# A change to a kernel

A Trainium2 kernel in Tile. Each change is traced through the code before it is run; then its result is given, and at the end why.

## The inputs

From the reference program:

~~~python
D_MODEL = 1024
BATCH = 1
SEQ = 512
DEPTH = 2
GRID_W = 64
CTX_LEN = 256
HEAD_DIM = 64
N_Q_HEADS = 8
N_KV_HEADS = 2
Q_PER_KV = N_Q_HEADS // N_KV_HEADS
ATTN_WIDTH = N_Q_HEADS * HEAD_DIM
KV_WIDTH = N_KV_HEADS * HEAD_DIM
WINDOW = 128
BLOCK = 128
ROPE_BASE = 10000.0
POOL_WINDOWS = (2, 4, 8, 16)
POOL_GROUP = 64
POOL_WIDTH = POOL_GROUP * len(POOL_WINDOWS)
CONV_WIDTH = 256
CONV_K = 31
N_BRANCH = 3
SPLIT_POOL = POOL_WIDTH
SPLIT_Q = SPLIT_POOL + ATTN_WIDTH
SPLIT_K = SPLIT_Q + KV_WIDTH
SPLIT_V = SPLIT_K + KV_WIDTH
SPLIT_CONV = SPLIT_V + 2 * CONV_WIDTH
IN_WIDTH = SPLIT_CONV + N_BRANCH * D_MODEL
D_FF = 4 * D_MODEL
ALPHA = (2 * DEPTH) ** 0.25
BETA = (8 * DEPTH) ** -0.25
LN_EPS = 1e-5
NEG = -1e30
kernel_name = "hybrid_pool_swa_conformer_deepnorm_dit"
_drawn_inputs = setup_inputs
def setup_inputs(seed: int = 0) -> dict:
    key = jax.random.key(seed)
    ks = jax.random.split(key, 32)
    f = jnp.float32
    D = D_MODEL
    def nrm(k, shape, s):
        return jax.random.normal(k, shape, f) * s
    return {
        "x": nrm(ks[0], (BATCH, SEQ, D), 1.0),
        "c": nrm(ks[1], (BATCH, D), 1.0),
        "ctx": nrm(ks[2], (BATCH, CTX_LEN, D), 1.0),
        "c_ctx": nrm(ks[3], (D,), 1.0),
        "w_mod": nrm(ks[4], (DEPTH, D, 6 * D), 0.5 * D ** -0.5),
        "b_mod": nrm(ks[5], (DEPTH, 6 * D), 0.02),
        "w_in": nrm(ks[6], (DEPTH, D, IN_WIDTH), D ** -0.5),
        "b_in": nrm(ks[7], (DEPTH, IN_WIDTH), 0.02),
        "pool_w": nrm(ks[8], (DEPTH, len(POOL_WINDOWS), POOL_GROUP, POOL_GROUP), POOL_GROUP ** -0.5),
        "pool_scale": 1.0 + nrm(ks[9], (DEPTH, POOL_WIDTH), 0.02),
        "w_pool_out": nrm(ks[10], (DEPTH, POOL_WIDTH, D), POOL_WIDTH ** -0.5),
        "attn_sink": nrm(ks[11], (DEPTH, N_Q_HEADS), 0.5),
        "w_attn_out": nrm(ks[12], (DEPTH, ATTN_WIDTH, D), ATTN_WIDTH ** -0.5),
        "conv_w": nrm(ks[13], (DEPTH, CONV_K, CONV_WIDTH), CONV_K ** -0.5),
        "conv_b": nrm(ks[14], (DEPTH, CONV_WIDTH), 0.02),
        "conv_ln_g": 1.0 + nrm(ks[15], (DEPTH, CONV_WIDTH), 0.02),
        "conv_ln_b": nrm(ks[16], (DEPTH, CONV_WIDTH), 0.02),
        "w_conv_out": nrm(ks[17], (DEPTH, CONV_WIDTH, D), CONV_WIDTH ** -0.5),
        "w_out": nrm(ks[18], (DEPTH, D, D), BETA * D ** -0.5),
        "ln1_g": 1.0 + nrm(ks[19], (DEPTH, D), 0.02),
        "ln1_b": nrm(ks[20], (DEPTH, D), 0.02),
        "w_mlp1": nrm(ks[21], (DEPTH, D, D_FF), D ** -0.5),
        "b_mlp1": nrm(ks[22], (DEPTH, D_FF), 0.02),
        "w_mlp2": nrm(ks[23], (DEPTH, D_FF, D), BETA * D_FF ** -0.5),
        "b_mlp2": nrm(ks[24], (DEPTH, D), 0.02),
        "ln2_g": 1.0 + nrm(ks[25], (DEPTH, D), 0.02),
        "ln2_b": nrm(ks[26], (DEPTH, D), 0.02),
    }
def setup_inputs(seed=0):
    import zlib
    import numpy as np
    out = dict(_drawn_inputs(seed))
    spreads = {}
    factors = {'ctx': 8.0,
     'c_ctx': 4.197,
     'b_mod': 3.352,
     'b_in': 8.0,
     'pool_scale': 8.0,
     'attn_sink': 8.0,
     'w_attn_out': 2.76,
     'conv_b': 8.0,
     'conv_ln_g': 8.0,
     'conv_ln_b': 8.0,
     'b_mlp1': 8.0,
     'b_mlp2': 8.0}
    for name, (base, spread) in spreads.items():
        noise = np.random.default_rng([zlib.crc32(name.encode()), seed]).standard_normal(out[name].shape)
        drawn = base * np.exp(spread * noise) if base else spread * noise
        out[name] = __import__('jax').numpy.asarray(drawn.astype(out[name].dtype))
    for name, factor in factors.items():
        out[name] = (out[name] * factor).astype(out[name].dtype)
    return out
~~~

## The kernel

This version passes the check below. Parts that the changes do not touch are left out, as marked.

~~~python
import heapq
from contextlib import ExitStack
import numpy as np
import concourse.bass as bass
import concourse.tile as tile
from concourse import mybir
from concourse._compat import with_exitstack
F32 = mybir.dt.float32
F32R = mybir.dt.float32r
AF = mybir.ActivationFunctionType
ALU = mybir.AluOpType
AX = mybir.AxisListType
PSUM = bass.MemoryType.PSUM
DRAM = bass.MemoryType.DRAM
P = 128
D = 1024
KD = D // P
TL, TC = 512, 256
TA = TL + TC
DEPTH = 2
NH, NKV, HD = 8, 2, 64
SCALE = HD ** -0.5
ALPHA = (2 * DEPTH) ** 0.25
EPS = 1e-5
NEG = -1e30
CK = 31
HALO = CK // 2
PADP = 8
RW = TL + 2 * PADP
RB = 5
NIN = 36
NF = 32
GRP = 4
NGRP = NF // GRP
NRING = 7
W_S = 3500
W_S3 = 12000
W_PT = 5000
W_CN = 10000
W_PV = 1800
NEXTRA = (4, 6)
W_CHAIN = ((51000, 33000, 45000, 45000, 45000, 45000),
           (30000, 42000, 30000, 30000),
           (35000, 35000, 35000, 35000, 80000, 60000))
ON_I0 = "G"
ON_I1 = "GV"
W_MOD = 13000
NST = 3
XTB = 6
WMB = 10
E_A = 100
E_B = 30
W_PP = 2800
W_PC = 0
MODV = (0, 2)
POST = 3
TAIL = 0
TAIL3 = 3
ON_L = "GV"
ON_C = "G"
MODVC = ()
W_VAL = 9000
EV_MOD = 3500
W_CONV0 = 145000
W_QR = 35000
W_PU = 10000
W_CT = 3000
EV_CONV = 2400
T_POOL, T_Q, T_K, T_V, T_A, T_B, T_G = 0, 2, 6, 7, 8, 10, 12
T_PRE = (T_A, T_B, T_A + 1, T_B + 1, T_POOL)
POOL_W = (2, 4, 8, 16)
SHUF = [(i + 16) % 32 for i in range(32)]
@with_exitstack
def backbone(ctx: ExitStack, tc: tile.TileContext, I: dict, out: bass.AP):
    nc = tc.nc
    V, S, G, T = nc.vector, nc.scalar, nc.gpsimd, nc.tensor
    cst = ctx.enter_context(tc.tile_pool(name="cst", bufs=1))
    ab = ctx.enter_context(tc.tile_pool(name="ab", bufs=1))
    dram = ctx.enter_context(tc.tile_pool(name="dram", bufs=1, space=DRAM))
    psa = ctx.enter_context(tc.tile_pool(name="psa", bufs=2, space=PSUM))
    cnt = {"n": 0}
    def uid(s):
        cnt["n"] += 1
        return f"{s}_{cnt['n']}"
    def bank(pool=None):
        return (pool or psa).tile([P, 512], F32, tag="ps", name=uid("ps"))
    def load(pool, ap, tag, **kw):
        t = pool.tile(list(ap.shape), F32, tag=tag, name=uid(tag), **kw)
        nc.sync.dma_start(out=t, in_=ap)
        return t
    ident = load(cst, I["ident"], "ident")
    idr = cst.tile([P, P], F32R, tag="idr", name="idr")
    V.tensor_copy(idr, ident)
    mhalf = cst.tile([P, 8], F32, tag="mhalf", name="mhalf")
    V.memset(mhalf, -0.5)
    unit = cst.tile([P, 2, 32], F32, tag="unit", name="unit")
# ... lines 97 to 99 left out
    sc = cst.tile([P, KD, 32], F32, tag="sc", name="sc")
    AB = [
        [ab.tile([P, KD, TA], F32R, tag=f"{n}{h}", name=f"act{n}{h}") for h in "hl"]
        for n in "ab"
    ]
    wp = ctx.enter_context(tc.tile_pool(name="wp", bufs=NRING))
    ring = {"n": 0, "lo": 0, "extra": None, "size": NRING, "on": "GGV", "early": 0}
    def raw():
        return wp.tile([P, 512], F32, tag="raw", name=uid("raw"), bufs=5)
    def weight_unit(ap):
        with tc.high_priority(ring["early"]):
            return weight_parts(ap)
    def weight_parts(ap):
        r = raw()
        nc.sync.dma_start(out=r, in_=ap)
        pool = wp if ring["n"] % ring["size"] < NRING else ring["extra"]
        ring["n"] += 1
        wh = pool.tile([P, 512], F32R, tag="wh", name=uid("wh"))
        wl = pool.tile([P, 512], F32R, tag="wl", name=uid("wl"))
        S.copy(wh, r)
        ring["lo"] += 1
        e = V if ring["on"][ring["lo"] % len(ring["on"])] == "V" else G
        e.tensor_tensor(out=wl, in0=r, in1=wh[:].bitcast(F32), op=ALU.subtract)
        return wh, wl
    def weight_a(ap):
        u = [weight_unit(ap[:, c:c + 512]) for c in range(0, ap.shape[1], 512)]
        def at(hl, k):
            return u[k // 4][hl][:, (k % 4) * P:(k % 4 + 1) * P]
        return at
    def mm_a_steps(w, x, ks, outs, w0=0, start=True, stop=True):
        for ps, sl in outs:
            for n, k in enumerate(ks):
                first, last = n == 0, n == len(ks) - 1
                for hl, xi in ((0, 0), (0, 1), (1, 0)):
                    T.matmul(ps, w(hl, w0 + n), x[xi][:, k, sl],
                             start=(start and first and hl == 0 and xi == 0),
                             stop=(stop and last and hl == 1))
                yield 3 * (sl.stop - sl.start)
    def mm_b_steps(ps, x, k0, n, tsl, w, cs=slice(0, 512)):
        for k in range(n):
            wh, wl = w[k][0][:, cs], w[k][1][:, cs]
            T.matmul(ps, x[0][:, k0 + k, tsl], wh, start=(k == 0), stop=False)
            T.matmul(ps, x[0][:, k0 + k, tsl], wl, start=False, stop=False)
            T.matmul(ps, x[1][:, k0 + k, tsl], wh, start=False, stop=(k == n - 1))
            yield 3 * (cs.stop - cs.start)
    modT = {}
    grow = {}
    def mod_steps(i, s, c0, n, chunk, psum=None, ps=None, row=None):
        q = n // 4
        ps = bank(psum) if ps is None else ps
        for k in range(KD):
            for j in range(4):
                if j == 0 or (j * q) % w.shape[-1] == 0:
                    w = chunk()
                    c = c0 + j * q
                    nc.sync.dma_start(out=w, in_=I["wmod"][i, s, k, :, c:c + w.shape[-1]])
                o = (j * q) % w.shape[-1]
                T.matmul(ps[32 * j:32 * j + 32, :q], sc[:, k, :], w[:, o:o + q],
                         start=(k == 0), stop=(k == KD - 1))
                if w.shape[-1] == q and j < 3:
                    yield
            yield
        mod_finish(i, s, c0, n, ps, row)
        yield
    def mod_sums_steps(i, s, chunk, psum):
        rows = 2 if i == 0 or s < 2 else 1
        acc = [chunk() for _ in range(rows)]
        for k in range(KD):
            w = chunk()
            nc.sync.dma_start(out=w, in_=I["wmod"][i, s, k])
            for r in range(rows):
                for h in range(2):
                    o, x = (t[:, h * 512:(h + 1) * 512] for t in (acc[r], w))
                    if k == 0:
                        V.tensor_scalar(out=o, in0=x, scalar1=sc[:, k, r:r + 1], scalar2=None, op0=ALU.mult)
                    else:
                        V.scalar_tensor_tensor(out=o, in0=x, scalar=sc[:, k, r:r + 1], in1=o,
                                               op0=ALU.mult, op1=ALU.add)
            yield
        ps = bank(psum)
        for r in range(rows):
            for j in range(4):
                T.matmul(ps[32 * j:32 * j + 32, :256], unit[:, r, :], acc[r][:, j * 256:(j + 1) * 256],
                         start=(r == 0), stop=(r == rows - 1))
        yield
        mod_finish(i, s, 0, D, ps, None)
        yield
    def mod_finish(i, s, c0, n, ps, row):
        q = n // 4
        if row is None:
            row = cst.tile([P, 256], F32, tag="row", name=uid("row"))
            nc.sync.dma_start(out=row, in_=I["bmod"][i, s])
        V.tensor_add(row, ps[:, :q], row)
        if s in (2, 5):
            V.tensor_scalar(out=row, in0=row, scalar1=(0.5 if s == 2 else 1.0) / ALPHA, scalar2=None,
                            op0=ALU.mult)
            d = dram.tile([2, D], F32, tag=f"g{i}{s}", name=uid("gd"))
            for j in range(4):
                nc.sync.dma_start(out=d[:, j * q:(j + 1) * q], in_=row[32 * j:32 * j + 2, :])
            grow[i, s] = d
        else:
# ... lines 201 to 203 left out
            if (i, s) not in modT:
                modT[i, s] = cst.tile([P, 2, KD], F32, tag=f"mT{i % 2}{s}", name=uid("mT"))
# ... lines 206 to 211 left out
    LS, CS = slice(0, TL), slice(TL, TA)
    def split(hi, lo, src, eh, el):
        if eh is S:
            S.copy(hi, src)
        else:
            eh.tensor_copy(hi, src)
        el.tensor_tensor(out=lo, in0=src, in1=hi.bitcast(F32), op=ALU.subtract)
    def stats(pool, n):
        return pool.tile([P, n, 6], F32, tag=f"st{n}", name=uid("st"), bufs=8 if n < 4 else 1)
    def ln_finish(pool, st, eps=EPS):
        mv = pool.tile([P, 2], F32, tag="mv", name=uid("mv"), bufs=6)
        V.bn_aggr(mv, st)
        rs = pool.tile([P, 3], F32, tag="rs", name=uid("rs"), bufs=6)
        V.tensor_scalar(out=rs[:, 0:1], in0=mv[:, 1:2], scalar1=eps, scalar2=None, op0=ALU.add)
        G.tensor_tensor(out=rs[:, 1:2], in0=rs[:, 0:1], in1=mhalf[:, 0:1], op=ALU.pow)
        V.scalar_tensor_tensor(out=rs[:, 2:3], in0=mv[:, 0:1], scalar=-1.0, in1=rs[:, 1:2],
                               op0=ALU.mult, op1=ALU.mult)
        return mv[:, 0:1], rs[:, 1:2], rs[:, 2:3]
    def ln_stats(pool, xt):
        st = stats(pool, 2)
        for h in range(2):
            V.bn_stats(st[:, h, :], xt[:, h * 512:(h + 1) * 512])
        return ln_finish(pool, st)
    def normalise(h, xt, nt, ln):
        mu, rs, nmr = ln
        if h == 0:
            V.tensor_scalar(out=nt, in0=xt, scalar1=mu, scalar2=rs, op0=ALU.subtract, op1=ALU.mult)
        else:
            S.activation(nt, xt, AF.Identity, bias=nmr, scale=rs)
    def modulate(pool, h, nt, i, s, st, dst, tt, onv):
        sh, scl = modT[i, s][:, st, :], modT[i, s + 1][:, st, :]
        ps = bank()
        for k in range(4):
            T.transpose(ps[:, k * P:(k + 1) * P], nt[:, k * P:(k + 1) * P], ident)
        hf = pool.tile([P, 4, P], F32, tag="hf", name=uid("hf"), bufs=2)
# ... lines 247 to 255 left out
        sl = (slice(None), slice(4 * h, 4 * h + 4), slice(tt * P, (tt + 1) * P))
        split(dst[0][sl], dst[1][sl], hf[:, :, :], S, G)
    def glu(pool, scratch, j, ps_a, ps_b, b_in, st):
        n = TL if st == 0 else TC
        sg = scratch("sgb")
        S.activation(sg[:, :n], ps_b, AF.Sigmoid, bias=b_in[:, T_B + j:T_B + j + 1])
        gl = pool.tile([P, n + 2 * HALO], F32, tag=f"gl{st}", name=uid("gl"), bufs=2)
        G.memset(gl[:, 0:HALO], 0.0)
        G.memset(gl[:, HALO + n:], 0.0)
        mid = gl[:, HALO:HALO + n]
        S.activation(mid, ps_a, AF.Identity, bias=b_in[:, T_A + j:T_A + j + 1])
        G.tensor_tensor(out=mid, in0=mid, in1=sg[:, :n], op=ALU.mult)
        return gl
    def conv_steps(pool, banks, cvec, gls, st, accs):
        n = TL if st == 0 else TC
        for j in range(2):
            gl, run = gls[j, st], banks(j)[:, :n]
            acc = pool.tile([P, n], F32, tag=f"ca{st}", name=uid("ca"), bufs=2)
# ... lines 274 to 315 left out
    def pool_branch(scratch, j, ps, b_in, inv, st, dst):
# ... lines 317 to 351 left out
        sl = (slice(None), 4 + j, slice(base, base + n))
        split(dst[0][sl], dst[1][sl], d[:, :], V, G)
    def rope(sh, qf, cs):
        V.stream_shuffle(out=sh, in_=qf[:, LS], mask=SHUF)
        G.tensor_tensor(out=sh, in0=sh, in1=cs[:, 1, :], op=ALU.mult)
        V.tensor_mul(qf[:, LS], qf[:, LS], cs[:, 0, :])
        V.tensor_add(qf[:, LS], qf[:, LS], sh)
    def softmax_pv(pp, pss, g, Pt, vtiles, negm, sums, V_, sink, dst, qsl):
        es = pp.tile([P, 4], F32, tag="es", name=uid("es"), bufs=2)
# ... lines 361 to 371 left out
        def transposes(ns):
            big = pss.tile([P, 1024], F32, tag="S", name=uid("pt"))
            for n in ns:
                pt = big[:, (n % 2) * 512:(n % 2 + 1) * 512]
                for a in range(4):
                    T.transpose(pt[:, a * P:(a + 1) * P], Pt[a][:, n * P:(n + 1) * P], ident)
                pts.append(pt)
# ... lines 379 to 381 left out
        for n0 in range(0, nt, 2):
# ... lines 383 to 385 left out
            for n in ns:
                ph = pp.tile([P, 512], F32R, tag="pth", name=uid("pth"), bufs=2)
                pl = pp.tile([P, 512], F32R, tag="ptl", name=uid("ptl"), bufs=2)
# ... lines 389 to 397 left out
        t1 = pp.tile([P, 512], F32R, tag="pth", name=uid("pth"), bufs=2)[0:64, :].bitcast(F32)
        t1 = t1.rearrange("p (a q) -> p a q", a=4)
        S.copy(t1, po[64:128, :].rearrange("p (a q) -> p a q", a=4))
        ot = pp.tile([P, 2, P], F32, tag="ot", name=uid("ot"), bufs=1)
# ... lines 402 to 404 left out
        sl = (slice(None), slice(4 + 2 * g, 6 + 2 * g), qsl)
        split(dst[0][sl], dst[1][sl], ot[:, :, :], V, G)
    def attn_ctx(pp, pss, g, nb, Q, KH, KL, V_, nsink, sink, dst):
        qsl = slice(TL + nb * P, TL + (nb + 1) * P)
        s = pss.tile([P, 1024], F32, tag="S", name=uid("S"))
# ... lines 410 to 414 left out
        negm = pp.tile([P, 4], F32, tag="ngm", name=uid("ngm"), bufs=3)
        mx = pp.tile([P, 4], F32, tag="mx", name=uid("mx"), bufs=3)
        V.tensor_reduce(out=mx, in_=s.rearrange("p (a k) -> p a k", a=4), axis=AX.X, op=ALU.max)
        V.scalar_tensor_tensor(out=negm, in0=mx, scalar=-SCALE, in1=nsink[:, 4 * g:4 * g + 4],
                               op0=ALU.mult, op1=ALU.min)
        sums = pp.tile([P, 4], F32, tag="sums", name=uid("sums"), bufs=3)
        Pt = []
        for a in range(4):
            p = pp.tile([P, 640], F32, tag="P", name=uid("P"), bufs=8)
# ... lines 424 to 428 left out
    def attn_lat(pp, pss, g, n, Q, KH, KL, V_, nsink, sink, dst, masks):
# ... lines 430 to 434 left out
        negm = pp.tile([P, 4], F32, tag="ngm", name=uid("ngm"), bufs=3)
        mx = pp.tile([P, 4], F32, tag="mx", name=uid("mx"), bufs=3)
        sums = pp.tile([P, 4], F32, tag="sums", name=uid("sums"), bufs=3)
        Pt = []
        for a in range(4):
            s = pss.tile([P, 1024], F32, tag="S", name=uid("S"))
# ... lines 441 to 455 left out
            p = pp.tile([P, 640], F32, tag="P", name=uid("P"), bufs=8)
# ... lines 457 to 464 left out
    def tick(cols):
        pe["t"] += cols
        while pe["due"] and pe["due"][0][0] <= pe["t"]:
            drain(heapq.heappop(pe["due"])[2])
        if pe["pace"] is not None and pe["t"] >= pe["next"]:
            pe["next"] = pe["t"] + pe["every"]
            next(pe["pace"], None)
    def drain(steps):
        for cols in steps:
            tick(cols)
    def later(cols, steps):
        pe["n"] += 1
        heapq.heappush(pe["due"], (pe["t"] + cols, pe["n"], steps))
    def flush():
        while pe["due"]:
            drain(heapq.heappop(pe["due"])[2])
    def ready(left):
        while len(pe["due"]) > left:
            drain(heapq.heappop(pe["due"])[2])
    def pace(steps, every, start=0):
        pe["pace"], pe["every"], pe["next"] = steps, every, pe["t"] + start
    consts = {}
    def fetch(i):
        consts[i] = [load(cst, I[n] if n == "inv" else I[n][i], n)
                     for n in ("b_in", "cvec", "inv", "psc", "sink")]
    def w_phase(i, A, B, has_ctx, pre, todo):
        outs_all = [(0, LS), (1, CS)] if has_ctx else [(0, LS)]
        LC = [sl for _, sl in outs_all]
        W = TA if has_ctx else TL
        with ExitStack() as ph:
            sm = ph.enter_context(tc.tile_pool(name=f"smW{i}", bufs=1, reuse_waits="tile"))
# ... lines 496 to 498 left out
            nsink = sm.tile([P, NH], F32, tag="nsink", name=uid("nsink"))
            V.tensor_scalar(out=nsink, in0=sink, scalar1=-1.0, scalar2=None, op0=ALU.mult)
            bg = sm.tile([P, 3 * KD], F32, tag="bg", name=uid("bg"))
            V.tensor_scalar(out=bg, in0=b_in[:, T_G:], scalar1=0.5, scalar2=None, op0=ALU.mult)
            mg = ph.enter_context(tc.tile_pool(name=f"mg{i}", bufs=4, reuse_waits="tile"))
            sgd = [dram.tile([P, W], F32, tag=f"sg{i}{m}", name=uid("sgd")) for m in range(KD)]
            mfd = [dram.tile([P, W], F32, tag=f"mf{i}{m}", name=uid("mfd")) for m in range(KD)]
            mf2 = mfd if has_ctx else [dram.tile([P, W], F32, tag=f"mf2{m}", name=uid("mfd"))
                                       for m in range(KD)]
            mix = ph.enter_context(ExitStack())
            kv = mix.enter_context(tc.tile_pool(name=f"kv{i}", bufs=1, reuse_waits="tile"))
            t12 = mix.enter_context(ExitStack())
            cp = t12.enter_context(tc.tile_pool(name=f"cp{i}", bufs=1, side="right", reuse_waits="tile"))
            def scratch(name):
                return cp.tile([P, RW], F32, tag="t", name=uid(name), bufs=RB)
# ... lines 514 to 518 left out
            psg = ph.enter_context(tc.tile_pool(name=f"psg{i}", bufs=2, space=PSUM, reuse_waits="tile"))
            pss = mix.enter_context(tc.tile_pool(name=f"pss{i}", bufs=2, space=PSUM, reuse_waits="tile"))
            if todo:
                pace((x for s in todo[:1] for x in mod_steps(i, s, 0, D, lambda: mg.tile(
                    [P, W], F32, tag="sg", name=uid("wm"))[:, :512])), 10000, 20000)
            def proj(t, sls):
                w = weight_a(I["win"][i, t])
                o = [(bank(psg)[:, :sl.stop - sl.start], sl) for sl in sls]
                drain(mm_a_steps(w, A, range(KD), o))
                return [x[0] for x in o]
            pend = []
            def gate_steps(m, b, w2=None, ks=(), done=None):
                t = KD * b + m
                w = weight_a(I["win"][i, T_G + t])
                g = mg.tile([P, W], F32, tag="sg", name=uid("sg"))
# ... lines 534 to 542 left out
                return g
            def piece(w, ks, w0, g, o, done):
                while ks[0] not in mixed:
                    yield None
                yield from branch_steps(w, ks, w0, g, [o], psg)
                if done:
                    done(g)
            def branch_steps(w, ks, w0, g, outs, pool):
                for _, sl in outs:
                    ps = bank(pool)[:, :sl.stop - sl.start]
                    yield from mm_a_steps(w, B, ks, [(ps, sl)], w0)
                    V.scalar_tensor_tensor(out=g[:, sl], in0=g[:, sl], scalar=1.0, in1=ps,
                                           op0=ALU.add, op1=ALU.mult)
            def gated_steps():
# ... lines 557 to 559 left out
                if not has_ctx:
# ... lines 561 to 564 left out
                    def merge(m, e):
                        d = mg.tile([P, W], F32, tag="sg", name=uid("sg"))
                        nc.sync.dma_start(out=d, in_=mfd[m])
                        G.tensor_tensor(out=d, in0=d, in1=e, op=ALU.add)
                        nc.sync.dma_start(out=mf2[m], in_=d)
# ... lines 570 to 576 left out
                def merge(m, e):
                    G.tensor_tensor(out=d[m], in0=d[m], in1=e, op=ALU.add)
                    nc.sync.dma_start(out=mfd[m], in_=d.pop(m))
# ... lines 580 to 587 left out
            def weight_half(m):
                w = weight_unit(I["wbr"][i, m][:, 0:4 * P])
                return lambda hl, k: w[hl][:, k * P:(k + 1) * P]
            mixed = set()
            other = gated_steps()
            def cover(cols):
                while cols > 0:
                    c = next(other, None)
                    if c is None:
                        return
                    tick(c)
                    cols -= c
            cs = load(kv, I["cs"], "cs")
            if has_ctx:
                masks = kv.tile([P, 2, P], F32R, tag="masks", name=uid("masks"))
                V_ = kv.tile([P, 6, NKV, P], F32R, tag="V", name=uid("V"))
            else:
                masks = B[1][:, 6, CS].rearrange("p (m k) -> p m k", m=2)
                V_ = B[1][:, 0:6, CS].rearrange("p t (g d) -> p t g d", g=NKV)
            KH = [kv.tile([P, TA], F32R, tag=f"kh{g}", name=uid("kh")) for g in range(NKV)]
            KL = [kv.tile([P, TA], F32R, tag=f"kl{g}", name=uid("kl")) for g in range(NKV)]
            def channels(t, sls):
                qf = kv.tile([P, TA], F32, tag="qf", name=uid("qf"))
                w = weight_a(I["win"][i, t])
                for sl in sls:
                    ps = bank(psg)[:, :sl.stop - sl.start]
                    drain(mm_a_steps(w, A, range(KD), [(ps, sl)]))
                    S.activation(qf[:, sl], ps, AF.Identity, bias=b_in[:, t:t + 1])
                return qf
            def query(Q, g, jj, temp):
                t = T_Q + 2 * g + jj
                qf = channels(t, LC)
                rope(temp, qf, cs)
                qf = qf[:, :W].rearrange("p (b c) -> p b c", c=TC)
                for par in range(2):
                    r = slice(64 * par, 64 * par + 64)
                    ro = slice(64 - 64 * par, 128 - 64 * par)
                    q = Q[2 * jj + par]
                    S.copy(q[r], qf[r])
                    V.tensor_tensor(out=q[ro], in0=qf[r], in1=q[r].bitcast(F32), op=ALU.subtract)
# ... lines 628 to 637 left out
            def stages(gen, branch):
                yield 0
                wait = next(gen, None)
                if wait is None:
                    mixed.add(branch)
                else:
                    later(wait, stages(gen, branch))
            def convolution():
                accs = []
                yield from conv_steps(cp, lambda j: bank(), cvec, gls, 0, accs)
                later(W_CT, stages(conv_norm(cp, scratch, cvec, accs, 0, B), 2))
# ... lines 649 to 651 left out
            def values():
                pt = pss.tile([P, 1024], F32, tag="S", name=uid("vt"))
                for t in range(6):
                    T.transpose(pt[:, t * P:(t + 1) * P], vf[:, t * P:(t + 1) * P], ident)
                src = pt[:, :6 * P].rearrange("p (t g d) -> p t g d", t=6, g=NKV)
                for g in range(NKV):
                    for t in (slice(0, 4), slice(4, 6)):
                        vh, vl = (V_[:, t, g, c:c + 64] for c in (0, 64))
                        S.copy(vh, src[:, t, g, :])
                        V.tensor_tensor(out=vl, in0=src[:, t, g, :], in1=vh.bitcast(F32), op=ALU.subtract)
                yield 0
# ... lines 663 to 672 left out
            def queries():
                return [kv.tile([P, W], F32R, tag=f"q{a}", name=uid("q"))[:, :].rearrange(
                    "p (b c) -> p b c", c=TC) for a in range(4)]
            Q = queries()
# ... lines 677 to 681 left out
            def pool_products():
                for j in range(2):
                    pw = scratch("pw")[:, :P]
                    nc.sync.dma_start(out=pw, in_=I["poolw"][i, j])
                    pwh = cp.tile([P, P], F32R, tag="pwh", name=uid("pwh"))
                    pwl = cp.tile([P, P], F32R, tag="pwl", name=uid("pwl"))
# ... lines 688 to 700 left out
            if has_ctx:
                accs = {}
                for st, _ in outs_all:
                    big = pss.tile([P, 1024], F32, tag="S", name=uid("cp"))
# ... lines 705 to 721 left out
            pp = mix.enter_context(tc.tile_pool(name=f"pp{i}", bufs=1, side="right", reuse_waits="tile"))
            def rope_temp():
                if not has_ctx:
                    return scratch("rt")[:, :TL]
                return pp.tile([P, TL], F32, tag="rt", name=uid("rt"), bufs=1)
            if todo:
                for _ in pe["pace"]:
                    pass
                pace((x for s in todo[1:] for x in mod_steps(i, s, 0, D, lambda: pp.tile(
                    [P, 256], F32, tag="wm", name=uid("wm"), bufs=3))), EV_MOD)
            def items():
                nq = None
                for g in range(NKV):
                    if g:
                        Q[:] = nq or queries()
                        if not nq:
                            for jj in range(2):
                                query(Q, g, jj, rope_temp())
                    for n in range(4):
                        if not has_ctx and g == 0 and n in (1, 2):
                            nq = nq or [B[0][:, 2 * a:2 * a + 2, CS] for a in range(4)]
                            query(nq, 1, n - 1, rope_temp())
                        yield attn_lat(pp, pss, g, n, Q, KH, KL, V_, nsink, sink, B, masks)
                        if has_ctx and n % 2:
                            yield attn_ctx(pp, pss, g, n // 2, Q, KH, KL, V_, nsink, sink, B)
            queue, flight = items(), {"n": 0, "scores": False, "busy": False, "products": None, "held": []}
            def launch():
                while flight["n"] < 2 and not flight["scores"] and not flight["busy"]:
                    flight["busy"] = True
                    x = next(queue, None)
                    flight["busy"] = False
                    if x is None:
                        return
                    flight["n"] += 1
                    flight["scores"] = True
                    later(0, block_steps(x))
# ... lines 758 to 777 left out
            def resume(x):
                flight["products"] = x
                yield from block_steps(x)
# ... lines 781 to 794 left out
            fin = ph.enter_context(tc.tile_pool(name=f"fin{i}", bufs=3, reuse_waits="tile"))
            drain(other)
            for m in range(KD):
                w = weight_a(I["wbr"][i, m][:, 4 * P:8 * P])
                g = fin.tile([P, W], F32, tag="g", name=uid("fg"))
                nc.sync.dma_start(out=g, in_=sgd[m])
                d = fin.tile([P, W], F32, tag="d", name=uid("fd"))
# ... lines 802 to 809 left out
    xres = {}
    def m_phase(i, A, B, has_ctx, last, todo):
        NT = 6 if has_ctx else 4
        ph = ExitStack()
        psp = ExitStack()
        wx = ph.enter_context(tc.tile_pool(name=f"wx{i}", bufs=NEXTRA[not has_ctx], reuse_waits="tile"))
        sm = ph.enter_context(tc.tile_pool(name=f"smM{i}", bufs=1, reuse_waits="tile"))
        bcp = ph.enter_context(tc.tile_pool(name=f"bc{i}", bufs=4, side="right", reuse_waits="tile"))
        psb = psp.enter_context(tc.tile_pool(name=f"psbM{i}", bufs=5, space=PSUM, reuse_waits="tile"))
        psm = psp.enter_context(tc.tile_pool(name=f"psmM{i}", bufs=1, space=PSUM, reuse_waits="tile"))
        ring.update(extra=wx, size=NRING + NEXTRA[not has_ctx], n=0)
        ws = [weight_unit(I["wout"][i, 0, k]) for k in range(KD)]
        b1 = load(sm, I["b1"][i], "b1")
        def bcast(ap, name):
            t = bcp.tile([P, D], F32, tag="bc", name=uid(name))
            nc.sync.dma_start(out=t, in_=ap.partition_broadcast(P))
            return t
        def rows(tag):
            return [sm.tile([P, D], F32, tag="R", name=uid(tag), bufs=NT) for _ in range(NT)]
        def temp(name):
            return sm.tile([P, 512], F32, tag="t5", name=uid(name), bufs=4)
        def half(src, h):
            t = temp("xh")
            nc.sync.dma_start(out=t, in_=src[:, h * 512:(h + 1) * 512])
            return t
        def post(y, st, lng, lnb, mode=POST):
            mu, rs, nmr = ln_finish(sm, st, EPS / ALPHA ** 2)
            for h in range(2):
                yh, hs = y[:, h * 512:h * 512 + 512], slice(h * 512, h * 512 + 512)
                if (mode >> h) & 1:
                    V.scalar_tensor_tensor(out=yh, in0=yh, scalar=mu, in1=lng[:, hs],
                                           op0=ALU.subtract, op1=ALU.mult)
                    V.scalar_tensor_tensor(out=yh, in0=yh, scalar=rs, in1=lnb[:, hs],
                                           op0=ALU.mult, op1=ALU.add)
                else:
                    S.activation(yh, yh, AF.Identity, bias=nmr, scale=rs)
                    V.tensor_mul(yh, yh, lng[:, hs])
                    G.tensor_tensor(out=yh, in0=yh, in1=lnb[:, hs], op=ALU.add)
        def norm_mod(y, li, s, tt, wait):
            ln = ln_stats(sm, y)
            for h in range(2):
                yh = y[:, h * 512:(h + 1) * 512]
                normalise(1, yh, yh, ln)
            p0 = tc.cur_priority
            def transposes():
                for h in range(2):
                    with tc.high_priority(tc.cur_priority - p0):
                        modulate(sm, h, y[:, h * 512:(h + 1) * 512], li, s, tt // 4, B, tt,
                                 MODVC if s == 0 else MODV)
                    yield 1024
            later(wait, transposes())
        gb = [bcast(grow[i, 2][st], "g1") for st in range(2 if has_ctx else 1)]
        lng, lnb = bcast(I["ln1_g"][i], "lng"), bcast(I["ln1_b"][i], "lnb")
        R = rows("R")
        sts = [stats(sm, 2) for _ in range(NT)]
        x1d = [dram.tile([P, D], F32, tag=f"x1_{i}_{tt}", name=uid("x1d")) for tt in range(NT)]
        passes = [(0, range(2)), (1, range(4)), (0, range(2, 4))]
        if has_ctx:
            passes = [(0, range(2)), (1, range(4)), (0, range(2, NT)), (1, range(4, NT))]
        seen = set()
        for h, tts in passes:
            if seen:
                ring["early"] = E_A
                ws = [weight_unit(I["wout"][i, h, k]) for k in range(KD)]
                ring["early"] = 0
            hs = slice(h * 512, (h + 1) * 512)
            for tt in tts:
                xh = half(xres[tt], h)
                ps = bank(psb)
                drain(mm_b_steps(ps, A, 0, KD, slice(tt * P, (tt + 1) * P), ws))
                V.tensor_mul(ps, ps, gb[tt // 4][:, hs])
                V.tensor_add(R[tt][:, hs], ps, xh)
                V.bn_stats(sts[tt][:, h, :], R[tt][:, hs])
                if tt in seen:
                    post(R[tt], sts[tt], lng, lnb)
                    nc.sync.dma_start(out=x1d[tt], in_=R[tt])
                    norm_mod(R[tt], i, 3, tt, W_CHAIN[0 if has_ctx else 1][tt])
                seen.add(tt)
        acc = None
        streams = [LS] + ([CS] if has_ctx else [])
        def hidden(ps, sl, ft, k):
            n = sl.stop - sl.start
            r = temp("hr")[:, :n]
            S.activation(r, ps, AF.Relu, bias=b1[:, ft:ft + 1])
            S.activation(r, r, AF.Square)
            split(A[0][:, k, sl], A[1][:, k, sl], r, V, V)
        def mlp1(ft, sls, w=None):
            w = w or weight_a(I["w1"][i, ft])
            for sl in sls:
                ps = bank(psb)[:, :sl.stop - sl.start]
                drain(mm_a_steps(w, B, range(KD), [(ps, sl)]))
                hidden(ps, sl, ft, ft % (2 * GRP))
        def mlp2(g, ws, tts, hs=(0, 1), outer=False):
            order = [(h, tt) for tt in tts for h in hs] if outer else [(h, tt) for h in hs for tt in tts]
            for h, tt in order:
                if (g, h) not in ws:
                    ws[g, h] = [weight_unit(I["w2"][i, g, h, k]) for k in range(GRP)]
                parts = [slice(0, 512)]
                if last and done.get((tt, h)) == NGRP - 1 and tt == NT - 1:
                    parts = [slice(0, 256), slice(256, 512)]
                pss = []
                for cs in parts:
                    pss.append(bank(psb)[:, cs])
                    drain(mm_b_steps(pss[-1], A, (g * GRP) % (2 * GRP), GRP, slice(tt * P, (tt + 1) * P),
                                     ws[g, h], cs))
                ps = pss[0]
                hs_ = slice(h * 512, (h + 1) * 512)
                a = acc[tt][:, hs_]
                done[tt, h] = done.get((tt, h), 0) + 1
                if done[tt, h] < NGRP:
                    V.tensor_add(a, ps, a)
                    if done[tt, h] == NGRP - 1:
                        V.tensor_mul(a, a, gb[tt // 4][:, hs_])
                        G.tensor_tensor(out=a, in0=a, in1=half(x1d[tt], h), op=ALU.add)
                    continue
                for cs, ps in zip(parts, pss):
                    V.tensor_mul(ps, ps, gb[tt // 4][:, hs_][:, cs])
                    V.tensor_add(a[:, cs], ps, a[:, cs])
                st = sts[tt]
                m = st.shape[1] // 2
                for n in range(m):
                    V.bn_stats(st[:, h * m + n, :], a[:, n * 512 // m:(n + 1) * 512 // m])
                if done[tt, 1 - h] < NGRP:
                    continue
                post(acc[tt], sts[tt], lng, lnb, POST if not last else TAIL3 if tt == NT - 1 else TAIL)
                if last:
                    for q in range(2):
                        qs = slice(q * 512, q * 512 + 512)
                        nc.sync.dma_start(out=out[tt * P:(tt + 1) * P, qs], in_=acc[tt][:, qs])
                    continue
                if tt < 4:
                    xres[tt] = dram.tile([P, D], F32, tag=f"x2_{i}_{tt}", name=uid("x2d"))
                    nc.sync.dma_start(out=xres[tt], in_=acc[tt])
                norm_mod(acc[tt], i + 1, 0, tt, W_CHAIN[2][tt])
        done = {}
        w = [weight_a(I["w1"][i, f]) for f in range(GRP)]
        acc = rows("acc")
        for t in acc:
            nc.sync.dma_start(out=t, in_=I["b2"][i].partition_broadcast(P))
        w2s = {}
        for n, sl in enumerate([slice(0, 256), slice(256, 512)] + ([CS] if has_ctx else [])):
            ready(2 if n == 0 or (n == 1 and has_ctx) else 0)
            for f in range(len(w)):
                mlp1(f, [sl], w[f])
            if n == 0 and not has_ctx:
                mlp2(0, w2s, range(2), (0,))
            if n == 1 and has_ctx:
                w.append(weight_a(I["w1"][i, GRP]))
                mlp1(GRP, [LS], w[GRP])
        ring["on"] = "GGV"
        if todo:
            pace((x for a in todo for x in mod_sums_steps(*a, lambda: bcp.tile(
                [P, D], F32, tag="bc", name=uid("wm")), psm)), W_MOD)
        for g in range(NGRP):
            if len(w) <= (g + 1) * GRP < NF:
                mlp1((g + 1) * GRP, streams)
            if g == NGRP - 2:
                if todo:
                    for _ in pe["pace"]:
                        pass
                pace(None, 0)
                gb = [bcast(grow[i, 5][st], "g2") for st in range(2 if has_ctx else 1)]
                lng, lnb = bcast(I["ln2_g"][i], "lng"), bcast(I["ln2_b"][i], "lnb")
                sts = [stats(sm, 4 if last and tt == NT - 1 else 2) for tt in range(NT)]
            if g == 0 and not has_ctx:
                mlp2(g, w2s, range(2, 4), (0,))
                mlp2(g, w2s, range(4), (1,))
            elif g < NGRP - 2 or (g == NGRP - 2 and not has_ctx):
                mlp2(g, w2s, range(NT))
            elif g == NGRP - 2:
                mlp2(g, w2s, range(4))
            else:
                ring["on"] = ON_L
                mlp2(g, w2s, range(4), outer=True)
                if has_ctx:
                    ring["on"] = ON_C
                    mlp2(g, w2s, range(4, NT))
                    w2s = {}
                    ring["early"] = E_B
                    mlp2(g - 1, w2s, range(4, NT))
                    ring["early"] = 0
            w2s = {k: v for k, v in w2s.items() if k[0] >= g}
            for f in range(1, GRP):
                if g + 1 < NGRP:
                    mlp1((g + 1) * GRP + f, streams)
        pre = None
        if not last:
            ws = [weight_a(I["win"][i + 1, t]) for t in T_PRE]
            pss = [bank(psb) for _ in T_PRE]
            for c in (0, 256):
                ready(2 if c else 4)
                for w, ps in zip(ws, pss):
                    drain(mm_a_steps(w, B, range(KD), [(ps[:, c:c + 256], slice(c, c + 256))]))
            flush()
            fetch(i + 1)
            pre = {"ps": pss, "close": psp.close}
        ring.update(extra=None, size=NRING, n=0)
        ph.close()
        if last:
            psp.close()
        return pre
    A, B = AB
    for tt in range(6):
        xres[tt] = I["x"][tt * P:(tt + 1) * P, :] if tt < 4 else I["ctx"][(tt - 4) * P:(tt - 3) * P, :]
    ring["on"] = "V"
    with tc.manual_schedule(engines={mybir.EngineType.PE}):
        psp = ExitStack()
        psb = psp.enter_context(tc.tile_pool(name="psb", bufs=5, space=PSUM, reuse_waits="tile"))
        with tc.tile_pool(name="init", bufs=1, reuse_waits="tile") as ip, \
                tc.tile_pool(name="psi", bufs=1, space=PSUM, reuse_waits="tile") as psi:
# ... lines 1020 to 1022 left out
            nT = ip.tile([P, KD, TA], F32, tag="nT", name="nT")
            xts = []
            for tt in range(6):
                xts.append(ip.tile([P, D], F32, tag="xt", name=uid("xt"), bufs=6))
                nc.sync.dma_start(out=xts[tt], in_=xres[tt])
            brow = load(ip, I["bmod0"], "brow")
            def mods(c):
                pm = bank(psi)
                for n, s in enumerate((1, 0)):
                    yield from mod_steps(0, s, c * 512, 512, lambda: ip.tile(
                        [P, 512], F32, tag="wm", name=uid("wm"), bufs=WMB), ps=pm[:, n * 256:n * 256 + 256],
                        row=brow[:, 2 * s + c, :])
            def scale_shift(ks, st, sl, e):
                for k in ks:
                    sh, scl = modT[0, 0][:, st, k:k + 1], modT[0, 1][:, st, k:k + 1]
                    S.activation(A[0][:, k, sl], nT[:, k, sl], AF.Identity, bias=sh, scale=scl)
                    V.tensor_scalar(out=nT[:, k, sl], in0=nT[:, k, sl], scalar1=scl, scalar2=sh,
                                    op0=ALU.mult, op1=ALU.add)
                    e.tensor_tensor(out=A[1][:, k, sl], in0=nT[:, k, sl], in1=A[0][:, k, sl].bitcast(F32),
                                    op=ALU.subtract)
            steps = mods(0)
            for tt in range(6):
                ln = ln_stats(ip, xts[tt])
                for h in range(2):
                    hs = xts[tt][:, h * 512:(h + 1) * 512]
                    normalise(h, hs, hs, ln)
                    ps = bank()
                    for k in range(4):
                        T.transpose(ps[:, k * P:(k + 1) * P], hs[:, k * P:(k + 1) * P], ident)
# ... lines 1052 to 1059 left out
            for _ in steps:
                pass
            pres = [bank(psb) for _ in T_PRE]
            for c in range(2):
                ring["on"] = (ON_I0, ON_I1)[c]
                ws = [weight_a(I["win"][0, t][:, c * 512:c * 512 + 512]) for t in T_PRE]
                scale_shift(range(4 * c, 4 * c + 4), 0, LS, V)
# ... lines 1067 to 1080 left out
        for i in range(DEPTH):
# ... lines 1082 to 1085 left out
            A, B = B, A
# ... lines 1087 to 1101 left out
    def cols(w, n):
        return w.reshape(DEPTH, KD, P, n, P).transpose(0, 3, 2, 1, 4).reshape(DEPTH, n, P, KD * P)
# ... lines 1104 to 1139 left out
        tt = np.arange(8)
# ... lines 1141 to 1147 left out
def kernel(**inputs):
# ... lines 1149 to 1152 left out
    I = {
        k[3:]: nc.dram_tensor(k, v.shape, mybir.dt.from_np(v.dtype), kind="ExternalInput").ap()
        for k, v in arrays.items()
    }
    out = nc.dram_tensor("out_0", (TL, D), F32, kind="ExternalOutput").ap()
# ... lines 1158 to 1162 left out
~~~

## The check

Each version is built for the chip and then run in the instruction-level simulator with its race detector on. The run must end, and the outputs must be finite and agree with the reference within bounds. A version can fail by a data race, a semaphore race, a deadlock, NaN or inf, wrong values, a read of memory that it has not written, or a refusal by the build. The simulator fills memory that was never written with NaN and refuses most reads of bytes that still belong to an earlier tile. Tile gives a tile its slot at its first write; tiles of one tag take their slots in the order in which the code first writes them, while other ready work may be reordered; a deadlock over slots is found when the kernel is built.

## Change 1, to the kernel above

~~~diff
--- before.py
+++ after.py
@@ -38,7 +38,7 @@
 W_PT = 5000
 W_CN = 10000
 W_PV = 1800
-NEXTRA = (4, 6)
+NEXTRA = (4, 8)
 W_CHAIN = ((51000, 33000, 45000, 45000, 45000, 45000),
            (30000, 42000, 30000, 30000),
            (35000, 35000, 35000, 35000, 80000, 60000))
@@ -135,12 +135,12 @@
                              start=(start and first and hl == 0 and xi == 0),
                              stop=(stop and last and hl == 1))
                 yield 3 * (sl.stop - sl.start)
-    def mm_b_steps(ps, x, k0, n, tsl, w, cs=slice(0, 512)):
+    def mm_b_steps(ps, x, k0, n, tsl, w, cs=slice(0, 512), start=True, stop=True):
         for k in range(n):
             wh, wl = w[k][0][:, cs], w[k][1][:, cs]
-            T.matmul(ps, x[0][:, k0 + k, tsl], wh, start=(k == 0), stop=False)
+            T.matmul(ps, x[0][:, k0 + k, tsl], wh, start=(start and k == 0), stop=False)
             T.matmul(ps, x[0][:, k0 + k, tsl], wl, start=False, stop=False)
-            T.matmul(ps, x[1][:, k0 + k, tsl], wh, start=False, stop=(k == n - 1))
+            T.matmul(ps, x[1][:, k0 + k, tsl], wh, start=False, stop=(stop and k == n - 1))
             yield 3 * (cs.stop - cs.start)
     modT = {}
     grow = {}
@@ -925,22 +925,46 @@
                 for cs, ps in zip(parts, pss):
                     V.tensor_mul(ps, ps, gb[tt // 4][:, hs_][:, cs])
                     V.tensor_add(a[:, cs], ps, a[:, cs])
-                st = sts[tt]
-                m = st.shape[1] // 2
-                for n in range(m):
-                    V.bn_stats(st[:, h * m + n, :], a[:, n * 512 // m:(n + 1) * 512 // m])
-                if done[tt, 1 - h] < NGRP:
-                    continue
-                post(acc[tt], sts[tt], lng, lnb, POST if not last else TAIL3 if tt == NT - 1 else TAIL)
-                if last:
-                    for q in range(2):
-                        qs = slice(q * 512, q * 512 + 512)
-                        nc.sync.dma_start(out=out[tt * P:(tt + 1) * P, qs], in_=acc[tt][:, qs])
-                    continue
-                if tt < 4:
-                    xres[tt] = dram.tile([P, D], F32, tag=f"x2_{i}_{tt}", name=uid("x2d"))
-                    nc.sync.dma_start(out=xres[tt], in_=acc[tt])
-                norm_mod(acc[tt], i + 1, 0, tt, W_CHAIN[2][tt])
+                finish(tt, h)
+        def finish(tt, h):
+            hs_ = slice(h * 512, (h + 1) * 512)
+            a, st = acc[tt][:, hs_], sts[tt]
+            m = st.shape[1] // 2
+            for n in range(m):
+                V.bn_stats(st[:, h * m + n, :], a[:, n * 512 // m:(n + 1) * 512 // m])
+            if done[tt, 1 - h] < NGRP:
+                return
+            post(acc[tt], sts[tt], lng, lnb, POST if not last else TAIL3 if tt == NT - 1 else TAIL)
+            if last:
+                for q in range(2):
+                    qs = slice(q * 512, q * 512 + 512)
+                    nc.sync.dma_start(out=out[tt * P:(tt + 1) * P, qs], in_=acc[tt][:, qs])
+                return
+            if tt < 4:
+                xres[tt] = dram.tile([P, D], F32, tag=f"x2_{i}_{tt}", name=uid("x2d"))
+                nc.sync.dma_start(out=xres[tt], in_=acc[tt])
+            norm_mod(acc[tt], i + 1, 0, tt, W_CHAIN[2][tt])
+        def context_end(g, ws):
+            tts = range(4, NT)
+            pss = {(tt, h): bank(psb) for tt in tts for h in range(2)}
+            for gg, first in ((g, True), (g - 1, False)):
+                for h in range(2):
+                    if (gg, h) not in ws:
+                        ring["early"] = E_B
+                        ws[gg, h] = [weight_unit(I["w2"][i, gg, h, k]) for k in range(GRP)]
+                        ring["early"] = 0
+                    for tt in tts:
+                        ps, hs_ = pss[tt, h], slice(h * 512, (h + 1) * 512)
+                        drain(mm_b_steps(ps, A, (gg * GRP) % (2 * GRP), GRP, slice(tt * P, (tt + 1) * P),
+                                         ws[gg, h], start=first, stop=not first))
+                        done[tt, h] += 1
+                        if not first:
+                            x1 = half(x1d[tt], h)
+                            V.tensor_add(ps, ps, acc[tt][:, hs_])
+                            V.tensor_mul(ps, ps, gb[1][:, hs_])
+                            V.tensor_add(acc[tt][:, hs_], ps, x1)
+                            finish(tt, h)
+                    del ws[gg, h]
         done = {}
         w = [weight_a(I["w1"][i, f]) for f in range(GRP)]
         acc = rows("acc")
@@ -949,13 +973,18 @@
         w2s = {}
         for n, sl in enumerate([slice(0, 256), slice(256, 512)] + ([CS] if has_ctx else [])):
             ready(2 if n == 0 or (n == 1 and has_ctx) else 0)
-            for f in range(len(w)):
+            for f in range(GRP):
                 mlp1(f, [sl], w[f])
-            if n == 0 and not has_ctx:
-                mlp2(0, w2s, range(2), (0,))
+            if not has_ctx:
+                if n == 0:
+                    mlp2(0, w2s, range(2), (0,))
+                    w.append(weight_a(I["w1"][i, GRP]))
+                mlp1(GRP, [sl], w[GRP])
             if n == 1 and has_ctx:
                 w.append(weight_a(I["w1"][i, GRP]))
                 mlp1(GRP, [LS], w[GRP])
+            if n == 2:
+                mlp1(GRP, [sl], w[GRP])
         ring["on"] = "GGV"
         if todo:
             pace((x for a in todo for x in mod_sums_steps(*a, lambda: bcp.tile(
@@ -983,11 +1012,7 @@
                 mlp2(g, w2s, range(4), outer=True)
                 if has_ctx:
                     ring["on"] = ON_C
-                    mlp2(g, w2s, range(4, NT))
-                    w2s = {}
-                    ring["early"] = E_B
-                    mlp2(g - 1, w2s, range(4, NT))
-                    ring["early"] = 0
+                    context_end(g, w2s)
             w2s = {k: v for k, v in w2s.items() if k[0] >= g}
             for f in range(1, GRP):
                 if g + 1 < NGRP:
~~~

### Trace

1. The hunks in order.
 - `NEXTRA = (4, 8)`: the `wx1` pool (tags `wh`, `wl`) of the phase without context goes from 6 to 8 slots per tag. Its ring goes from 13 to 15 units; the context phase stays at 7 + 4 = 11.
 - `mm_b_steps` gains `start` and `stop`, which touch only the PSUM flags of the first and last matmul.
 - The tail of `mlp2` moves into `finish(tt, h)`; `context_end(g, ws)` is new: four `psb` banks, `A`, weight units keyed in `ws`, `acc`, `x1d`, `gb[1]` and `sts`.
 - First `mlp1` loop: `range(GRP)` replaces `range(len(w))`; feature tile 4 (`w[GRP]`) is run at n = 0 and 1 without context, and at n = 2 with it.
 - Last group: `context_end(g, w2s)` replaces two `mlp2` calls, the `w2s = {}` between them and the `E_B` settings.

2. Does the larger `wx1` fit? Growth is 2 slots × 2 tags × 2048 = 8192 bytes per partition.
 - Large tiles of that phase: `ab` 4 × 24576 = 98304; `wp` 5 × 2048 + 14 × 2048 = 38912; `wx1` 16 × 2048 = 32768; `R` 4 × 4096 = 16384; `t5` 8192; `hf` 4096; `bc` 16384. Sum: 215040.
 - The printed tiles of the context W phase, passing: `ab` 98304, `wp` 38912, `mg` 4 × 3072 = 12288. In `kv`: `cs` 4096 (shape taken from its use), masks 1024, `V` 6144, KH/KL 12288, `qf` 3072, `q` 12288, giving 38912. In `pp`: P 20480, pth/ptl 8192, `ot` 1024, `rt` 2048, `wm` 3072, giving 34816. Sum: 223232, with the same `cst`.
 - The small tiles of `smM1` are about 1 KiB. The new peak stays below a footprint that already builds, so space closes.

3. Does the 15-unit ring of the second phase survive feature tile 4 moving earlier? A unit takes the slot of the unit 15 before it.
 - The `wout` passes take 0–7, 8–15 and 16–23. The four `weight_a` calls take 24–31, `mlp2(0, ..., range(2), (0,))` takes 32–35, and `w.append(weight_a(I["w1"][i, GRP]))` takes 36–37.
 - Units 24–31 are still read at n = 1, 32–35 at g = 0. Live span: 24–37, 14 units. Unit 38 takes slot 23, which is finished. It fits.

4. Is tile 4 computed once, from ready data? Without context, n = 0 runs `mlp1(GRP, [0:256])` and n = 1 runs `[256:512]`. Both follow `ready(...)`, as do f = 0..3 on the same columns. The result goes to `A[:, 4]`, outside group 0's k = 0..3.
 - At g = 0, `len(w) <= (g + 1) * GRP` is 5 <= 4, false, so it is not repeated; at g = 1, 5 <= 8 runs tile 8.
 - With context, n = 1 does LS and n = 2 does CS after f = 0..3, the old order. Closed.

5. PSUM in `context_end`, with g = 7 and NT = 6. `bank(psb)` is called four times out of five slots. First writes come as (4,0), (5,0), (4,1), (5,1).
 - Each bank sees `start=True` at k = 0 of group 7, then group 6 without start, with stop on its last matmul. One group owns each bank. The Trainium skill's PSUM page says a first-flag matmul clears the bits of its own bank and quadrants only, so interleaving four banks leaves the sums intact.
 - `drain` may run queued transposes in between, but those take `bank()` from `psa`. Nothing else takes `psb` there.

6. Arithmetic after the sum. In the context phase, context rows had `mlp2` calls for g = 0..5, so `done[tt, h]` is 6. It becomes 7, then 8 = NGRP. `acc` holds the bias plus six groups, unscaled, because the branch at `NGRP - 1` is not entered through `mlp2` for these rows.
 - `V.tensor_add(ps, ps, acc...)`, `V.tensor_mul(ps, ps, gb[1]...)` and `V.tensor_add(acc, ps, x1)` give gate × total + x1, matching the old formula. Each instruction has one PSUM input and an fp32 output.
 - `finish` at h = 0 sees `done[tt, 1]` = 7 and returns; at h = 1 it runs `post`. Closed.

7. Which weights does `context_end` read for group g − 1 = 6? The test is `if (gg, h) not in ws:`, with `ws` being `w2s`.
 - Question: is (6, h) still a key? At g = 6, `mlp2(g, w2s, range(4))` stores `ws[6, 0]` and `ws[6, 1]`. That iteration ends with `w2s = {k: v for k, v in w2s.items() if k[0] >= g}`, where 6 >= 6 keeps both.
 - At g = 7, `mlp2(g, w2s, range(4), outer=True)` adds (7, 0) and (7, 1) and removes nothing. `del ws[gg, h]` inside `context_end` removes only the key just finished.
 - So (6, 0) and (6, 1) are present and are not reloaded. The old `w2s = {}` was the line that forced a fresh load. The new matmuls therefore read the tiles loaded at g = 6.

8. Are those slots still theirs? The context ring has 11 units. Let u be the first unit of (6, 0).
 - (6, 0): u to u+3. (6, 1): u+4 to u+7.
 - Feature tiles 29, 30, 31 at the end of iteration 6: u+8, u+9; u+10, u+11; u+12, u+13.
 - (7, 0): u+14 to u+17. (7, 1): u+18 to u+21.
 - Unit u+11 takes the pool slot of u, in the same pool because selection is by `ring["n"] % ring["size"]`. Units u+12 to u+18 take those of u+1 to u+7. All eight units of group 6 are claimed before `context_end` starts.

9. What does that give: a stale read, or a wait? A tile is released only after all of its accessors, and the matmuls of `context_end` on (6, 0) are accessors of u.
 - The write `S.copy(wh, r)` of u+11 therefore waits for a matmul in `context_end`.
 - `mlp1(30, streams)` reads u+11. PE runs under `tc.manual_schedule(engines={mybir.EngineType.PE})`, so its matmuls stay in code order, and `mlp1(30)` precedes `context_end`.
 - The cycle: copy of u+11 → release of u → `context_end` matmul on (6, 0) → earlier PE matmul of `mlp1(30)` → copy of u+11. Priority through `ring["early"]` cannot break it, since the load under that setting is never reached.
 - The slot is not handed over early, so neither stale bytes nor a race is met first.

10. Remaining check: `context_end` on group 7 uses u+14 to u+21, the newest eight, all within 11, so that half is sound. `A` still holds group 6 in k = 0..3, since (6 × 4) % 8 = 0, and group 7 in k = 4..7; no feature tile follows group 7.

11. Weighing: space, the 15-unit ring, PSUM flags and arithmetic close. The retained keys (6, 0) and (6, 1) make a slot cycle on every schedule of the first M phase, with a fixed PE order. The forecast is a deadlock over `wh`/`wl` slots, found when the kernel is built.

Verdict before the run: it deadlocks (chance of passing: 4 in 100).

### Result

The version deadlocked.

~~~text
DeadlockException: Deadlock detected!
Tile wh_1912_10638 (needed by I-10640, InstTensorCopy from kernel.py::119) is waiting for a slot of tag 'wh' of pool 'wx0' (bufs=4); all of that tag's slots are held by wh_1855_10308, wh_1858_10314, wh_1861_10320, wh_1872_10398.
Tile raw_1940_10760 (needed by I-10761, InstDMACopy from kernel.py::114) is waiting for a slot of tag 'raw' of pool 'wp' (bufs=5); all of that tag's slots are held by raw_1911_10636, raw_1914_10642, raw_1921_10708, raw_1924_10714, raw_1937_10754.
Tile wh_1938_10756 (needed by I-10758, InstTensorCopy from kernel.py::119) is waiting for a slot of tag 'wh' of pool 'wp' (bufs=7); all of that tag's slots are held by wh_1852_10302, wh_1875_10404, wh_1878_10410, wh_1881_10416, wh_1928_10722, wh_1931_10728, wh_1935_10750.
If the tiles on a line above must be live at the same time, raise bufs= for their tag or give some of them another tag.
  line 1183, in kernel: with tile.TileContext(nc) as tc:
~~~

## Trying a fix

Steps 7 to 9 found it: the kept keys (6, 0), (6, 1). `wh_1855` to `wh_1872` are four of their units and fill `wx0`. Recounted, `wh_1912` is feature tile 31's first unit, u+12. The repair drops group 6's keys before `context_end`, restoring the reload.

~~~diff
--- before.py
+++ after.py
@@ -1013,4 +1013,5 @@
                 if has_ctx:
                     ring["on"] = ON_C
+                    w2s = {k: v for k, v in w2s.items() if k[0] >= g}
                     context_end(g, w2s)
             w2s = {k: v for k, v in w2s.items() if k[0] >= g}
~~~

Group 6's first tiles now end with `mlp2(6)`, before feature tiles 29 to 31 on PE. In `context_end` the eight units of group 7 are used first; the reloaded units then reuse slots whose last readers come earlier. Live keys stay at eight of eleven units, and `T_PRE` needs ten afterwards. No tile grows. The remaining risk is a fault the deadlock hid, in the four `psb` banks or the second phase's longer ring; both counts close. Chance of passing: 90 in 100.

The patched version passed the check.

The patch cures the fault: group 6's tiles end their use at g = 6 and are loaded anew. The pass shows that the build and the sums hold together; no hunk was tested alone, and the patched version was not run on a chip. It gives up reuse of the units loaded at g = 6. The eight in "Live keys stay at eight of eleven units" is right only for units still to be read: until the added line the dictionary names sixteen, and a key that is not read again holds no slot. Another place to mend, untried, is the filter at the end of the iteration, with `k[0] > g`.

## Why change 1 failed

The check gives the rule: a tile takes its slot at its first write, in code order within its tag, so a slot must be released before the next tile of a full pool can be written. When every slot of the full pool is held by a tile whose release waits for PE work behind the next tile's own reader in the fixed PE order, no release can ever come. Before the change, `w2s = {}` kept the last use of the group 6 tiles loaded at g = 6 ahead of the feature tiles that needed the slots.

On a chip. The build stops while the instructions are being ordered, so no program exists and nothing reaches a chip.

The trace in hindsight. The forecast of a deadlock was right, and step 7 decided it: with the keys retained, group 6 was not reloaded.

Step 8 is false where it says "Unit u+11 takes the pool slot of u". The index modulo the ring picks only the pool; the unit then takes any free slot there. Group 6 begins at unit 138, and 138 % 11 = 6, so u lies in `wp` and the next four units in `wx0`. Unit u+11 also belongs to `wp`, where tile 29 had freed slots. "Units u+12 to u+18 take those of u+1 to u+7" fails likewise: the message shows u+16 to u+18 (`wh_1928`, `wh_1931`, `wh_1935`) holding `wp` slots beside u+5 to u+7.

Step 9 is false where it says "The write `S.copy(wh, r)` of u+11 therefore waits". The cycle closes one unit later, through `mlp1(31)` and not `mlp1(30)`. Step 3's "A unit takes the slot of the unit 15 before it" has the same error, though its 14-unit span stands.

Step 10 is false where it says "all within 11, so that half is sound". With group 6 kept, sixteen units are still to be read in `context_end`. The message's third entry shows u+19 (`wh_1938`), a unit of (7, 1), waiting in a full `wp` whose slots are freed only in `context_end`, while `mlp2` of group 7 must read u+19 before that.

The patched version's pass agrees with steps 2, 4 and 6 on the space, the move of tile 4 and the sums in `context_end`.

To carry over. When a dictionary of loaded weight tiles outlives its loop and a reset of it is removed, list which remaining keys are read again, and count the pool slots their tiles hold until that last read against the units that must be loaded before it in the fixed PE order.
